# A change to a kernel

A Trainium2 kernel in raw Bass. Each change is traced through the code before it is run; then its result is given, and at the end why.

## The inputs

From the reference program:

~~~python
D_MODEL = 1024
BATCH = 1
SEQ = 512
DEPTH = 2
HEAD_DIM = 64
MLA_HEADS = 8
MLA_NOPE = 64
MLA_ROPE = 32
MLA_V = 64
MLA_Q_LORA = 384
MLA_KV_LORA = 256
ROPE_THETA = 10000.0
SWA_HEADS = 8
SWA_KV_HEADS = 2
SWA_WINDOW = 128
REL_BUCKETS = 32
REL_MAX_DIST = 128
FOX_HEADS = 16
D_FF = 4 * D_MODEL
D_PLE = 256
BLOCK_Q = 128
DN_ALPHA = (2 * DEPTH) ** 0.25
DN_BETA = (8 * DEPTH) ** -0.25
NORM_EPS = 1e-5
NEG_INF = -1e30
N_EVEN = (DEPTH + 1) // 2
N_ODD = DEPTH // 2
EVEN_SPLIT = (MLA_Q_LORA, MLA_KV_LORA, MLA_ROPE, SWA_HEADS * HEAD_DIM,
              SWA_KV_HEADS * HEAD_DIM, SWA_KV_HEADS * HEAD_DIM)
EVEN_IN = MLA_Q_LORA + MLA_KV_LORA + MLA_ROPE + (SWA_HEADS + 2 * SWA_KV_HEADS) * HEAD_DIM
EVEN_MIX = MLA_HEADS * MLA_V + SWA_HEADS * HEAD_DIM
ODD_SPLIT = (FOX_HEADS * HEAD_DIM, FOX_HEADS * HEAD_DIM, FOX_HEADS * HEAD_DIM, FOX_HEADS)
ODD_IN = 3 * FOX_HEADS * HEAD_DIM + FOX_HEADS
ODD_MIX = FOX_HEADS * HEAD_DIM
DEPTH_2 = 1
GLA_HEADS = 4
GLA_DK = 64
def setup_inputs(seed=0):
    out = dict(first_inputs(seed))
    for name, value in second_inputs(seed + 1).items():
        if name != "x":
            out[name + "_2"] = value
    return out
def setup_inputs(seed=0):
    import zlib
    import numpy as np
    out = dict(_drawn_inputs(seed))
    spreads = {}
    factors = {'ev_q_norm': 8.0,
     'ev_kv_norm': 8.0,
     'ev_sinks': 32.602,
     'ple_b_gate': 7.487,
     'b_gate_2': 8.0,
     'gla_norm_g_2': 7.882,
     'norm2_g_2': 4.797,
     'norm_f_g_2': 22.575,
     'rel_bias': 3.003}
    for name, (base, spread) in spreads.items():
        noise = np.random.default_rng([zlib.crc32(name.encode()), seed]).standard_normal(out[name].shape)
        drawn = base * np.exp(spread * noise) if base else spread * noise
        out[name] = __import__('jax').numpy.asarray(drawn.astype(out[name].dtype))
    for name, factor in factors.items():
        out[name] = (out[name] * factor).astype(out[name].dtype)
    return out
~~~

## The kernel

This version passes the check below. Parts that the changes do not touch are left out, as marked.

~~~python
from contextlib import ExitStack
import numpy as np
import concourse.bass as bass
from concourse import mybir
F32 = mybir.dt.float32
F32R = mybir.dt.float32r
ALU = mybir.AluOpType
ACT = mybir.ActivationFunctionType
P = 128
S = 512
T = S // P
D = 1024
# ... lines 13 to 16 left out
WS = 2
DEPTH = 2
ALPHA = (2 * DEPTH) ** 0.25
LN_EPS, RMS_EPS = 1e-5, 1e-6
BIG = 1e30
HD = 64
MLA_H, SWA_H, FOX_H = 8, 8, 16
ROPE = 32
MLA_SCALE = (HD + ROPE) ** -0.5
Q_LORA, KV_LORA = 384, 256
BUCKETS, MAX_DIST, WINDOW = 32, 128, 128
D_FF, D_FF2 = 4096, 2816
HT_TILES = D_FF // P
PLE_K = 2
GLA_H, DK, DV, GCH = 4, 64, 128, 64
NCH = S // GCH
RANK = 16
GATE_NORM = 16.0
STAGES = [("cq", 4), ("ckv", 4), ("qs", 4), ("kn", 1), ("uq", 3), ("vm", 1), ("out0", 8),
          ("up0", 32), ("down0", 32), ("ple0", 10),
          ("fox", 24), ("out1", 8), ("up1", 32), ("down1", 32), ("ple1", 10),
          ("gla", 24), ("out2", 8), ("ffn", 44), ("down2", 22)]
FIRST, CHUNKS = {}, 0
for _name, _n in STAGES:
    FIRST[_name] = CHUNKS
    CHUNKS += _n
CAUSAL_AT = [0, 128, 384, 768]
WINDOW_AT = [0, 128, 384, 640]
CAUSAL_S = [(0, 0), (2, 0), (0, 128), (1, 0)]
WINDOW_S = [(0, 0), (0, 128), (1, 0), (1, 256)]
CAUSAL_ORDER = [(3, 1), (0, 3), (2, 3), (1, 4)]
WINDOW_ORDER = [(0, 2), (1, 2), (2, 4), (3, 4)]
CAUSAL_T = [0, 512, 1024, 896]
WINDOW_T = [0, 256, 512, 768]
LATENTS = (3, 4, 0, 1, 2)
CONST_ALL = 16 * 10
E_FIRST = 6
E_FOX = 12
FOX0 = 16
SPLIT_K = 3
HALVES = (slice(0, S // 2), slice(S // 2, S))
def ready_parts(b, k, half):
    base = KD + (KD + SPLIT_K) * b
    return base + (half * SPLIT_K + k + 1 if k < SPLIT_K else SPLIT_K + k + 1)
def kind_of(h):
    return "mla" if h < MLA_H else "swa" if h < FOX0 else "fox"
def block_order(kind):
    return WINDOW_ORDER if kind == "swa" else CAUSAL_ORDER
def item_slot(h):
    return h % 2 if h < MLA_H else h // 2 % 2
def prob_slots(h):
    return 3 if h < FOX0 else 4
def staged_count(h):
    if h < MLA_H:
        return h
    pair = (h - MLA_H) // 2
    if h < FOX0:
        return MLA_H + 1 + (0, 2, 3, 4)[pair]
    return MLA_H + 5 + 2 * ((h - FOX0) // 2 + 1)
# ... lines 76 to 81 stand in the diff
    j = (h - MLA_H) // 2
    return j + 4 * (h % 2)
def out_tile(h):
    return h // 2 if h < FOX0 else (h - FOX0) // 2
class Order:
    def __init__(self, engine, sem):
        self.engine, self.sem, self.n, self.extra = engine, sem, 0, 0
    def __call__(self, instruction):
        self.n += 1
        instruction.then_inc(self.sem, 1)
        self.engine.wait_ge(self.sem, self.n + self.extra)
    def mark(self, instruction):
        self.n += 1
        instruction.then_inc(self.sem, 1)
    def settled(self):
        self.engine.wait_ge(self.sem, self.n + self.extra)
    def stand(self):
        self.n += 1
        self.engine.sem_inc(self.sem, 1)
def over_chunks(engine, a, b, body):
    n = (b - a) // RAW
    if n > 1:
        with engine.Fori(0, n) as i:
            for j in range(a, a + RAW):
                body(i, j)
    elif n:
        for j in range(a, a + RAW):
            body(0, j)
    for j in range(a + n * RAW, b):
        body(0, j)
def program(nc, d, out):
    ctx = ExitStack()
    with ctx:
        def sb(name, shape, dt=F32, at=ctx):
            return at.enter_context(nc.sbuf_tensor(name, shape, dt))
        def sem(name):
            return ctx.enter_context(nc.semaphore(name))
        X = sb("X", [P, T, D])
        XTH = sb("XTH", [P, KD, S], F32R)
        XTL = sb("XTL", [P, KD, S], F32R)
        RW = sb("RW", [P, RAW, CHUNK])
        WH = sb("WH", [P, WS, CHUNK], F32R)
        WL = sb("WL", [P, WS, CHUNK], F32R)
        IDENT = sb("IDENT", [P, P])
        MASKROW = sb("MASKROW", [P, S])
        CHUNKTRI = sb("CHUNKTRI", [P, P])
        IDENT_R = sb("IDENT_R", [P, P], F32R)
        TRI_R = sb("TRI_R", [P, P], F32R)
        CHUNKTRI_R = sb("CHUNKTRI_R", [P, P], F32R)
        IDLE = sb("IDLE", [P, P], F32R)
        ZERO = sb("ZERO", [P, P], F32R)
        SPARE = sb("SPARE", [P, 64])
        EPS = sb("EPS", [P, 2])
        GAINS = sb("GAINS", [P, 7, KD])
        BIASES = sb("BIASES", [P, 4, KD])
        ONE = sb("ONE", [P, 1])
        MV = sb("MV", [P, T, 2])
        STD = sb("STD", [P, T])
        RSTD = sb("RSTD", [P, T])
# ... lines 141 to 144 left out
        PS = ctx.enter_context(nc.psum_tensor("PS", [P, 8, S], F32))
        PSF = PS[:, :, :].rearrange("p b n -> p (b n)")
# ... lines 147 to 179 left out
        PTH = sb("PTH", [P, 2, 1280], F32R, at=attend)
        PTL = sb("PTL", [P, 2, 1280], F32R, at=attend)
# ... lines 182 to 335 left out
        normed = sem("normalised")
        last_normed = sem("last_normalised")
        turned = sem("probs_turned")
        pt_hi = sem("probs_hi")
        pt_lo = sem("probs_lo")
# ... lines 341 to 404 left out
        def _(sp):
            def load(i, j):
                if j >= RAW:
                    sp.wait_ge(lo_split, j - RAW + 1 + RAW * i)
                sp.dma_start(RW[:, j % RAW, :], d["stream"][RAW * i + j]).then_inc(landed[j % RAW], 16)
            sp.dma_start(RW[:, 0, 0:UNIT], d["stream"][0][:, 0:UNIT]).then_inc(half_landed, 16)
            sp.dma_start(RW[:, 0, UNIT:], d["stream"][0][:, UNIT:]).then_inc(landed[0], 16)
            for j in range(1, RAW):
                if j >= 2:
                    sp.wait_ge(xs_landed[j - 2], 16)
                load(0, j)
            def load_row(h):
                if h == FOX0:
                    sp.wait_ge(rows_stored, 16)
                if h >= FOX0 + 2:
                    sp.wait_ge(masked, 4 * (h - 1))
                src = d["gate_rows"][h - FOX0:h - FOX0 + 1, :].to_broadcast([P, S])
                sp.dma_start(BC[:, h % 2, :], src).then_inc(bc_landed[h % 2], 16)
            over_chunks(sp, RAW, FIRST["fox"] + 19, load)
            load_row(FOX0)
            load_row(FOX0 + 1)
            over_chunks(sp, FIRST["fox"] + 19, FIRST["out1"] + RAW, load)
            for h in range(FOX0 + 2, FOX0 + FOX_H):
                load_row(h)
            over_chunks(sp, FIRST["out1"] + RAW, CHUNKS, load)
            ends = [(t, slice(0, D)) for t in range(T - 1)] + [(T - 1, half) for half in OUT_HALVES]
            for j, (t, w) in enumerate(ends):
                sp.wait_ge(y_ready, Y_BASE[7] + j + 1)
                sp.dma_start(out[:, t, w], X[:, t, w]).then_inc(out_stored, 16)
            sp.wait_ge(out_stored, 16 * len(ends))
        @block.gpsimd
        def _(pool):
            own = Order(pool, pool_own)
            def cut(i, j, b=None):
                pool.wait_ge(landed[j % RAW], 16 * (j // RAW + 1) + 16 * i)
                if j >= WS:
                    pool.wait_ge(chunk_used, j - WS + 1 + RAW * i)
                pool.sem_inc(hi_split, 1)
                pool.tensor_scalar(WH[:, j % WS, :], RW[:, j % RAW, :], 1.0, 1.0,
                                   ALU.mult, ALU.mult).then_inc(hi_split, 1)
                pool.wait_ge(hi_split, 2 * (j + 1) + 2 * RAW * i)
                if b is not None:
                    pool.wait_ge(xt_ready, ready_parts(b, SPLIT_K - 1, 0))
                pool.tensor_tensor(WL[:, j % WS, :], RW[:, j % RAW, :], WH[:, j % WS, :].bitcast(F32),
                                   ALU.subtract).then_inc(lo_split, 1)
            def stage(hi, lo, src, done):
                own(pool.tensor_scalar(hi, src, 1.0, 1.0, ALU.mult, ALU.mult))
                pool.tensor_tensor(lo, src, hi.bitcast(F32), ALU.subtract).then_inc(done, 1)
            def stage_mla(h):
                s = h % 2
                stage(AQH[0:96, s, :], AQL[0:96, s, :], QM[0:96, h, :], staged)
            def stage_pair(s, q, k):
                stage(AQH[:, s, :], AQL[:, s, :], q, staged)
                stage(AKH[:, s, :], AKL[:, s, :], k, staged)
            def stage_queries(s, q):
                stage(AQH[:, s, :], AQL[:, s, :], q, staged)
            def stage_values(s, v):
                stage(AVH[:, s, :, :], AVL[:, s, :, :], v, vstaged)
            def normalise(h):
                kind, s = kind_of(h), h % prob_slots(h)
                pool.wait_ge(summed, h + 1)
                at = (WINDOW_AT + [896]) if kind == "swa" else (CAUSAL_AT + [1280])
# ... lines 467 to 472 stand in the diff
                w = slice(UNIT * half, UNIT * (half + 1))
                pool.wait_ge(here, 16)
                pool.tensor_scalar(WH[:, 0, w], RW[:, 0, w], 1.0, 1.0, ALU.mult, ALU.mult).then_inc(hi_split, 1)
                pool.wait_ge(hi_split, half + 1)
                pool.tensor_tensor(WL[:, 0, w], RW[:, 0, w], WH[:, 0, w].bitcast(F32),
                                   ALU.subtract).then_inc(done, 1)
            cut(0, 1)
            pool.wait_ge(hi_split, 6)
            pool.tensor_tensor(WL[:, 0, :], RW[:, 2, :], WH[:, 0, :].bitcast(F32),
                               ALU.subtract).then_inc(lo_split, 1)
            cut(0, 3)
            over_chunks(pool, RAW, FIRST["out0"], cut)
            pool.wait_ge(plain_out, 4)
            pool.wait_ge(first_staged, 1)
            stage_mla(1)
            pool.wait_ge(plain_out, 5)
            stage_values(0, VM[:, :, 0:P])
            normalise(0)
            pool.wait_ge(scored, 4)
            pool.wait_ge(queries_summed, 1)
            stage_mla(2)
            for s in range(15):
                h = s + 3
                if h < MLA_H:
                    pool.wait_ge(scored, 4 * (h - 1))
                    if h == 4:
                        pool.wait_ge(evac, E_FIRST)
                    stage_mla(h)
                    if h == 3:
                        cut(0, FIRST["out0"])
                elif h % 2 == 0 and h < FOX0:
                    pool.wait_ge(scored, 28 if h == MLA_H else 4 * (h - 2))
                    if h < MLA_H + 4:
                        stage_pair(h // 2 % 2, QS[:, (h - MLA_H) // 2, :], KS[:, :])
                    else:
                        stage_queries(h // 2 % 2, QS[:, (h - MLA_H) // 2, :])
                normalise(s + 1)
                p = (s + 1) // 2
                if s % 2 and p < 6:
                    if p >= 2:
                        pool.wait_ge(o_ready, 2 * p - 2)
                    stage_values(p % 2, VM[:, :, p * P:(p + 1) * P] if p < 4 else VS[:, :, :])
            c = FIRST["fox"] + 16
            def cut_stages(a, ends, z):
                for b, name in ends:
                    over_chunks(pool, a, FIRST[name] + 1, cut)
                    cut(0, FIRST[name] + 1, b)
                    a = FIRST[name] + 2
                over_chunks(pool, a, z, cut)
            cut_stages(FIRST["out0"] + WS - 1, ((0, "up0"), (1, "ple0"), (2, "fox")), c + 3)
            pool.wait_ge(evac, E_FOX - 3)
            stage(AQH[:, 0, :], AQL[:, 0, :], QF[:, 0, :], staged)
            cut(0, c + 3)
            stage(AKH[:, 0, :], AKL[:, 0, :], KF[:, 0, :], staged)
            cut(0, c + 4)
            stage(AQH[:, 1, :], AQL[:, 1, :], QF[:, 1, :], staged)
            cut(0, c + 5)
            stage(AKH[:, 1, :], AKL[:, 1, :], KF[:, 1, :], staged)
# ... lines 531 to 549 left out
        def _(pe):
# ... lines 551 to 594 left out
            def features(c, bank, r=0, freed=None, steps=None):
                columns, k_tiles = (0, P, 2 * P, 3 * P), KD
                for k in range(k_tiles):
# ... lines 598 to 600 left out
                    for m, col in enumerate(columns):
# ... lines 602 to 642 left out
            def wide_end(c, a, b, parts_ready=None):
                chunk(c)
                for t in (0, 1):
                    wide_tile(t, c, *a, False, False)
                if parts_ready:
                    pe.wait_ge(hs_ready, parts_ready)
                for t in range(T):
                    if t >= 2:
                        x = wide_tile(t, c, *a, False, False)
                        if t == T - 1:
                            x.then_inc(chunk_used, 1)
                    if t == 0:
                        h, l = b
                        pe.wait_ge(hi_split, 2 * (c + 2))
                        for n in range(2):
                            w = slice(UNIT * n, UNIT * (n + 1))
                            mm(PS[:, n, :], h[:, 0:P], WH[:, (c + 1) % WS, w], False, False)
                            mm(PS[:, n, :], l[:, 0:P], WH[:, (c + 1) % WS, w], False, False)
                        chunk(c + 1)
                        for n in range(2):
                            w = slice(UNIT * n, UNIT * (n + 1))
                            x = mm(PS[:, n, :], h[:, 0:P], WL[:, (c + 1) % WS, w], False, True)
                    else:
                        x = wide_tile(t, c + 1, *b, False, True)
                    x.then_inc(*((tile_done, 1) if t < T - 1 else (chunk_used, 1)))
            def outward(c, heads):
                for k in range(KD - 2):
                    wide(c + k, 0, XTH[:, k, :], XTL[:, k, :], k == 0,
                         late=(o_lo, heads) if k == 0 else None)
                wide_end(c + KD - 2, *((XTH[:, k, :], XTL[:, k, :]) for k in (KD - 2, KD - 1)))
            def qk(h):
                kind, s = kind_of(h), item_slot(h)
                if h:
                    pe.wait_ge(staged, staged_count(h))
                else:
                    pe.wait_ge(first_staged, 1)
                    pe.wait_ge(keys_lo, 4)
                if h:
                    pe.wait_ge(masked, 4 * h)
                a = 0 if kind == "mla" else HD * (h % 2)
                rows = slice(a, a + (96 if kind == "mla" else HD))
                for step, (i, _) in enumerate(block_order(kind)):
                    k0 = max(0, i - 1) * P if kind == "swa" else 0
                    n = (i + 1) * P - k0
                    bank, col = (WINDOW_S if kind == "swa" else CAUSAL_S)[i]
                    q = slice(i * P, (i + 1) * P)
                    o = PS[:, bank, col:col + n]
                    if kind == "mla":
                        kh, kl = KMH[rows, h, 0:n], key_lo(h)[rows, 0, 0:n]
                    else:
                        kh, kl = AKH[rows, s, k0:k0 + n], AKL[rows, s, k0:k0 + n]
                    x = mm3(o, AQH[rows, s, q], AQL[rows, s, q], kh, kl, True, kind != "fox")
                    if kind != "fox":
                        x.then_inc(scored, 1)
                    elif step % 2:
                        for j, _ in CAUSAL_ORDER[step - 1:step + 1]:
                            bank, col = CAUSAL_S[j]
                            diagonal = slice(col + j * P, col + (j + 1) * P)
                            x = mm(PS[:, bank, diagonal], IDENT_R[:, :], TRI_R[:, :], False, True)
# ... lines 702 to 717 stand in the diff
                        x = pe.transpose(PSF[:, o:o + P], probs(h)[:, p:p + P], IDENT[:, :])
                x.then_inc(turned, 1)
# ... lines 720 to 737 stand in the diff
                                PTH[:, s, p], PTL[:, s, p], kb == 0, kb == 3)
                x.then_inc(o_ready, 1)
            def attend(first):
                last = first + 15
                if first == 0:
                    occupy(3, 8)
                for h in range(first, last + 1):
                    if h + 2 <= last:
                        qk(h + 2)
                    if h == FOX0:
                        pe.wait_ge(evac, E_FOX)
                    elif h == 0:
                        pe.wait_ge(plain_out, 6)
                        pe.wait_ge(late_rotated, 1)
                    if h == first + 1:
                        if first == 0:
                            pe.wait_ge(plain_out, 7)
                            pe.wait_ge(evac, 5)
                        occupy(7, 5)
                    turn(h)
                    if h > first:
                        pv(h - 1)
                pv(last)
            def turn_tile(b, t):
                add, kind, n = BOUND[b]
                if kind and t < T - 1:
                    pe.wait_ge(centred, 3 * n + t + 1)
                elif kind:
                    pe.wait_ge(last_centred, n + 1)
                else:
                    pe.wait_ge(y_ready, Y_BASE[b] + t + 1)
                if not add and t == 0:
                    pe.wait_ge(emb_z, 16 if kind else 8)
                elif not add and t >= 2:
                    pe.wait_ge(yt_copied, 5 * b + t - 1)
                src = YN[:, t, :] if kind == "rms" else X[:, t, :]
                for k in range(KD):
                    o = turned_at(b, t) + P * k
                    x = pe.transpose(PSF[:, o:o + P], src[:, k * P:(k + 1) * P], IDENT[:, :])
                x.then_inc(x_turned, 1)
            def boundary(b, c, embed=None):
                add, kind, n = BOUND[b]
                if kind and not add:
                    pe.wait_ge(emb_z, 16)
                    occupy(4, 8)
                    pe.wait_ge(var_ready, 4 * n + T)
                    for bank in range(T):
                        clear(bank)
                turn_tile(b, 0)
                turn_tile(b, 1)
                if embed:
                    pe.wait_ge(yt_copied, 5 * b + 1)
                    embed(0)
                    embed(1)
                    turn_tile(b, 2)
                    pe.wait_ge(yt_copied, 5 * b + 2)
                    embed(2)
                    turn_tile(b, T - 1)
# ... lines 796 to 1102 left out
            def gates(_):
                pe.wait_ge(gla_prep, 2)
                for t in range(T):
                    x = mm(PSF[:, 2 * P * t:2 * P * (t + 1)], PAT[0:RANK + 1, t * P:(t + 1) * P],
# ... lines 1107 to 1196 left out
        def _(ve):
            own = Order(ve, ve_own)
            M, A, SUB, MAX, MIN = ALU.mult, ALU.add, ALU.subtract, ALU.max, ALU.min
# ... lines 1200 to 1206 left out
            for k in range(2):
                ve.wait_ge(xt_hi, k + 1)
                ve.tensor_tensor(XTL[:, k, :], XS[:, k, :], XTH[:, k, :].bitcast(F32), SUB).then_inc(xt_ready, 1)
            for j in range(1, 4):
                w = slice(2 * j, 2 * j + 2)
                ve.wait_ge(xt_hi, j + 2)
                ve.tensor_tensor(XTL[:, w, :], XS[:, w, :], XTH[:, w, :].bitcast(F32), SUB).then_inc(xt_ready, 2)
# ... lines 1214 to 1254 left out
            for n, f in enumerate(LATENTS):
# ... lines 1256 to 1260 left out
                ve.scalar_tensor_tensor(CTL[:, f, :], PS[:, 2 + n, :], GAIN[:, f:f + 1],
                                        CTH[:, f, :].bitcast(F32), M, SUB).then_inc(lat_lo, 1)
            ve.wait_ge(k_turned_hi, 1)
            ve.tensor_tensor(key_lo(0)[HD:96, 0, :], ROT[HD:96, 2, :], KMH[HD:96, 0, :].bitcast(F32),
                             SUB).then_inc(k_turned_lo, 1)
            for e in range(2):
                ve.wait_ge(plain_out, 1 + e)
                for m in range(0, T, 2):
                    h = 2 * m + e
                    ve.tensor_tensor(key_lo(h, 3)[0:HD, 0::2, :], PS[HD * e:HD * (e + 1), m:m + 2, :],
                                     KMH[0:HD, h:h + 3:2, :].bitcast(F32), SUB).then_inc(keys_lo, 1)
# ... lines 1272 to 1274 left out
            def rope(h, n, done):
                b, hs = slice(4 + h % 4, 4 + h % 4 + n), slice(h, h + n)
                own.mark(ve.scalar_tensor_tensor(turned_part(h, n), PS[96:P, b, :], -MLA_SCALE,
                                                 spread(rope_s, n), M, M))
                ve.scalar_tensor_tensor(QM[HD:96, hs, :], PS[HD:96, b, :], -MLA_SCALE, spread(rope_k, n),
                                        M, M).then_inc(done, 1)
                own.settled()
            def rope_sum(h, n):
                q = QM[HD:96, h:h + n, :]
                return ve.tensor_tensor(q, q, turned_part(h, n), A)
            ve.wait_ge(queries_out, 1)
            ve.wait_ge(k_turned_lo, 1)
            rope(0, 4, evac)
            ve.wait_ge(evac, 4)
            own(rope_sum(0, 2))
            ve.wait_ge(plain_out, 4)
            own(ve.tensor_copy(AQH[0:96, 0, :], QM[0:96, 0, :]))
            ve.tensor_tensor(AQL[0:96, 0, :], QM[0:96, 0, :], AQH[0:96, 0, :].bitcast(F32),
                             SUB).then_inc(first_staged, 1)
            rope_sum(2, 2).then_inc(queries_summed, 1)
            ve.wait_ge(queries_summed, 1)
            def sums(h):
                kind, s = kind_of(h), h % prob_slots(h)
                ve.wait_ge(expd, 4 * (h + 1))
                if kind == "swa":
                    ve.wait_ge(sunk, h - 7)
                    own(ve.tensor_tensor(SM[:, s, :], SM[:, s, :], ES[:, s, :], A))
                ve.reciprocal(SM[:, s, :], SM[:, s, :]).then_inc(summed, 1)
            def mask(h):
                kind, s = kind_of(h), h % prob_slots(h)
                if h >= FOX0 + 4:
                    ve.wait_ge(turned, h - 3)
                elif h >= 3:
                    ve.wait_ge(turned, min(h - 2, FOX0))
                if kind == "fox":
                    ve.wait_ge(bc_landed[h % 2], 16 * ((h - FOX0) // 2 + 1))
                for i, in_bank in block_order(kind):
                    n = min(i + 1, 2) * P if kind == "swa" else (i + 1) * P
                    at = (WINDOW_AT if kind == "swa" else CAUSAL_AT)[i]
                    bank, col = (WINDOW_S if kind == "swa" else CAUSAL_S)[i]
                    init = 3e38
                    if kind == "mla":
                        other = MASKROW[:, S - n:S]
                    elif kind == "swa":
                        g = swa_head(h)
                        other, init = BIAS[:, g, 2 * P - n:2 * P], NSINK[:, g:g + 1]
                    else:
                        other = BC[:, h % 2, 0:n]
                    ve.wait_ge(scored, 4 * h + in_bank)
                    x = ve.tensor_tensor_reduce(out=probs(h)[:, at:at + n], in0=PS[:, bank, col:col + n],
                                                in1=other, scale=1.0, scalar=init, op0=A, op1=MIN,
                                                accum_out=MN[:, s, i:i + 1])
                    x.then_inc(masked, 1)
            def exp_bias(h):
                if h >= FOX0:
                    s = h % prob_slots(h)
                    ve.wait_ge(masked, 4 * (h + 1))
                    cq = CTOK[:, :, h - FOX0:h - FOX0 + 1]
                    nb, mn = (v[:, s, :].unsqueeze(2) for v in (NB, MN))
# ... lines 1334 to 1343 stand in the diff
                ve.tensor_tensor(XTL[rows, tile, :], PS[rows, 6 + h % 2, :],
                                 XTH[rows, tile, :].bitcast(F32), SUB).then_inc(o_lo, 1)
            def attend(first):
                last = first + 15
                mask(first)
                exp_bias(first)
                if first == 0:
                    sums(first)
                    ve.wait_ge(chunk_used, FIRST["out0"])
                    rope(4, 2, late_rotated)
                mask(first + 1)
                exp_bias(first + 1)
                if first == 0:
                    rope(6, 2, evac)
                    ve.wait_ge(evac, 5)
                else:
                    sums(first)
                for h in range(first, last + 1):
                    early = h + 1 < MLA_H or h + 2 >= last
                    if early and h < last:
                        sums(h + 1)
                    if h + 2 <= last:
                        mask(h + 2)
                        exp_bias(h + 2)
                    if not early:
                        sums(h + 1)
                    if h >= first + 2:
                        out_lo(h - 2)
                    probs_lo(h)
                    if h == 0:
                        ve.wait_ge(late_rotated, 1)
                        rope_sum(4, 4).then_inc(evac, 1)
                        ve.wait_ge(evac, E_FIRST)
                out_lo(last - 1)
                out_lo(last)
            attend(0)
            added = [0]
            def affine(n, t):
                if t < T - 1:
                    ve.wait_ge(centred, 3 * n + t + 1)
                else:
                    ve.wait_ge(last_centred, n + 1)
                own(ve.tensor_tensor(X[:, t, :], X[:, t, :], G[:, 0, :], M))
                ve.tensor_tensor(X[:, t, :], X[:, t, :], G[:, 1, :], A).then_inc(y_ready, 1)
            def boundary(b, end, embedding_layer=None):
                add, kind, n = BOUND[b]
                layer = kind == "layer"
                def residual(t):
                    if add:
                        if t < T - 1:
                            ve.wait_ge(tile_done, 3 * added[0] + t + 1)
                        else:
                            ve.wait_ge(chunk_used, end)
                        a = ALPHA if layer else 1.0
                        if layer:
                            sums = PSF[:, D * t:D * (t + 1)]
                            own(ve.scalar_tensor_tensor(sums, X[:, t, :], a, sums, M, A,
                                                        accum_out=MV[:, t, 0:1]))
                            ve.tensor_scalar(MV[:, t, 0:1], MV[:, t, 0:1], -1.0 / D, None,
                                             M).then_inc(var_ready, 1)
                        else:
                            ve.scalar_tensor_tensor(X[:, t, :], X[:, t, :], a, PSF[:, D * t:D * (t + 1)],
# ... lines 1406 to 1410 left out
                def normed_tile(t):
                    x, scale_t, done = X[:, t, :], RSTD[:, t:t + 1], last_centred if t == T - 1 else centred
                    if layer:
                        ve.tensor_scalar(x, PSF[:, D * t:D * (t + 1)], MV[:, t, 0:1], scale_t,
# ... lines 1415 to 1424 left out
                if embedding_layer is not None:
                    ve.wait_ge(emb_hi, embedding_layer + 1)
                    ve.tensor_tensor(EL[:, :, :], ER[:, :, :], EH[:, :, :].bitcast(F32), SUB).then_inc(emb_ready, 1)
                def split(k, ts=slice(0, S)):
# ... lines 1429 to 1435 left out
                    ve.tensor_tensor(XTL[:, k, ts], y, XTH[:, k, ts].bitcast(F32), SUB).then_inc(xt_ready, 1)
# ... lines 1437 to 1509 left out
            def split_tile(k, r=0):
                h = HT[:, k + 2 * r, :]
                own(ve.tensor_copy(HSH[:, k % 2, :], h))
                ve.tensor_tensor(HSL[:, k % 2, :], h, HSH[:, k % 2, :].bitcast(F32), SUB).then_inc(hs_ready, 1)
# ... lines 1514 to 1568 left out
            def pad_parts(hi, lo, src, done):
# ... lines 1570 to 1572 left out
                ve.tensor_tensor(lo[:, :, 0:RANK], src[:, :, :], hi[:, :, 0:RANK].bitcast(F32), SUB).then_inc(done, 1)
# ... lines 1574 to 1586 left out
            ve.scalar_tensor_tensor(LF[:, :], LZ[:, :], 0.0, LA[:, :], MIN, SUB).then_inc(gates_log, 1)
# ... lines 1588 to 1622 left out
            own(ve.tensor_copy(gl, PSF[:, 0:T * 2 * P]))
# ... lines 1624 to 1627 left out
            ve.tensor_tensor(VL[:, :, :], PS[:, 4:8, :], VH[:, :, :].bitcast(F32), SUB).then_inc(evac, 1)
            ve.wait_ge(gla_act, 1)
            own(ve.scalar_tensor_tensor(gl, gl, 0.0, ga, MIN, SUB))
            own(ve.tensor_scalar(gl, gl, 1.0 / GATE_NORM, None, M))
            own(ve.tensor_copy(GLH[:, :, :], GL[:, :, :]))
            ve.tensor_tensor(GLL[:, :, :], GL[:, :, :], GLH[:, :, :].bitcast(F32), SUB).then_inc(gla_prep, 1)
# ... lines 1634 to 1637 left out
            ve.tensor_tensor(by_chunk(KK[:, :, :]), ends.to_broadcast([P, 2, NCH, GCH]),
                             by_chunk(BT[:, :, :]), SUB).then_inc(gla_prep, 1)
            for n, (o, src) in enumerate(((QI, QG), (KI, KG))):
# ... lines 1641 to 1643 left out
            def operands(t):
# ... lines 1645 to 1647 left out
                ve.tensor_tensor(KIL[:, :, :], KI[:, :, w], KIH[:, :, :].bitcast(F32), SUB)
                ve.tensor_tensor(QIL[:, :, :], QI[:, :, w], QIH[:, :, :].bitcast(F32), SUB).then_inc(gla_ops, 1)
            def cut_scores(t):
# ... lines 1651 to 1658 left out
                ve.tensor_tensor(KTL[:, :], PS[:, 5, 2 * P:4 * P], KTH[:, :].bitcast(F32), SUB)
                own.settled()
                ve.tensor_tensor(SML[:, :], SMF[:, :], SMH[:, :].bitcast(F32), SUB).then_inc(gla_cut, 1)
                if t < T - 1:
                    ve.wait_ge(gla_parts, t + 1)
            def states(t):
                ve.wait_ge(gla_kv, t + 1)
                for e in range(2):
                    own(ve.tensor_copy(STH[:, e, :, :], ST[:, :, :]))
                    x = ve.tensor_tensor(STL[:, e, :, :], ST[:, :, :], STH[:, e, :, :].bitcast(F32), SUB)
# ... lines 1669 to 1698 left out
            def output_lo(t):
                ve.wait_ge(gla_hi, t + 1)
                w = slice(t * P, (t + 1) * P)
                ve.tensor_tensor(OL[:, :, w], PS[:, turned_bank(t), :].rearrange("p (f n) -> p f n", f=4),
                                 OH[:, :, w].bitcast(F32), SUB).then_inc(out_cut, 1)
# ... lines 1704 to 1724 left out
            def conv_low(f):
                ve.wait_ge(conv_hi, f + 1)
                ve.tensor_tensor(XTL[:, 4 + f, :], CV[:, f, :], XTH[:, 4 + f, :].bitcast(F32), SUB).then_inc(conv_lo, 1)
# ... lines 1728 to 1742 left out
        def _(act):
# ... lines 1744 to 1752 left out
            for k, here in enumerate((xs_half, xs_landed[0])):
                act.wait_ge(here, 16)
                act.copy(XTH[:, k, :], XS[:, k, :]).then_inc(xt_hi, 1)
            for j in range(1, 4):
                w = slice(2 * j, 2 * j + 2)
                act.wait_ge(xs_landed[j], 16)
                act.copy(XTH[:, w, :], XS[:, w, :]).then_inc(xt_hi, 1)
# ... lines 1760 to 1762 left out
            act.copy(WH[:, 0, :], RW[:, 2, :]).then_inc(hi_split, 2)
            load(ONEHOT[:, :], d["onehot"], const_landed)
            load(REL[:, :], d["rel"], const_landed)
            load(IDENT[:, :], d["ident"], const_landed)
            load(MASKROW[:, :], d["maskrow"], const_landed)
            load(CHUNKTRI[:, :], d["chunktri"], const_landed)
            load(ROPET[:, :], d["rope"], const_landed)
            load(GAIN[:, :], d["gains"], const_landed)
            load(GAINS[:, :, :], d["gain_cols"], const_landed)
            load(BIASES[:, :, :], d["bias_cols"], const_landed)
            load(SINK[:, :], d["sinks"].to_broadcast([P, SWA_H]), const_landed)
            load(X[:, :, :], d["x"], x_landed)
            act.wait_ge(bias_out, 4)
            act.dma_start(d["bias_rows"], QM[:, :, 0:3 * P]).then_inc(bias_stored, 16)
            act.wait_ge(bias_stored, 16)
            load(BIAS[:, :, :], d["bias_skew"], bias_landed)
            act.wait_ge(k_rotated, 1)
            act.copy(KMH[HD:96, 0, :], ROT[HD:96, 2, :]).then_inc(k_turned_hi, 1)
            act.wait_ge(lat_sq, 1)
            act.activation(CSTD[:, :], CMV[:, :, 1], F.Sqrt, bias=EPS[:, 0:1]).then_inc(lat_std, 1)
            def spread_key(o, i, n):
                return act.copy(o, i.bitcast(F32).unsqueeze(1).to_broadcast([96 - HD, n, S]))
            act.wait_ge(k_turned_hi, 1)
            spread_key(KMH[HD:96, 1:, :], KMH[HD:96, 0, :], MLA_H - 1)
            for n, f in enumerate(LATENTS):
                act.wait_ge(lat_turned, n + 1)
                act.activation(CTH[:, f, :], PS[:, 2 + n, :], F.Copy, scale=GAIN[:, f:f + 1]).then_inc(lat_hi, 1)
            act.wait_ge(chunk_used, FIRST["uq"])
            for e in range(2):
                act.copy(KMH[0:HD, e::2, :], PS[HD * e:HD * (e + 1), 0:4, :]).then_inc(plain_out, 1)
            act.wait_ge(k_turned_lo, 1)
            spread_key(XTH[HD:96, T + 1:, :], key_lo(0)[HD:96, 0, :], T - 1)
            spread_key(XTL[HD:96, T:, :], key_lo(0)[HD:96, 0, :], T).then_inc(plain_out, 1)
            def queries(h, n):
                b = slice(4 + h % 4, 4 + h % 4 + n)
                act.activation(QM[0:HD, h:h + n, :], PS[0:HD, b, :], F.Copy, scale=-MLA_SCALE).then_inc(plain_out, 1)
            act.wait_ge(queries_out, 1)
            queries(0, 4)
            act.wait_ge(values_out, 1)
            act.copy(VM[:, :, :], PS[:, 0:4, :]).then_inc(plain_out, 1)
            def exps(h):
                kind, s = kind_of(h), h % prob_slots(h)
                at = (WINDOW_AT + [896]) if kind == "swa" else (CAUSAL_AT + [1280])
                bias = NB if kind == "fox" else MN
                if kind == "fox":
                    act.wait_ge(biased, h + 1 - FOX0)
                for done, (i, _) in enumerate(block_order(kind)):
                    if kind != "fox":
                        act.wait_ge(masked, 4 * h + done + 1)
                    p = probs(h)[:, at[i]:at[i + 1]]
                    act.activation(p, p, F.Exp, bias=bias[:, s, i:i + 1], scale=-1.0,
                                   accum_out=SM[:, s, i:i + 1]).then_inc(expd, 1)
                if kind == "swa":
                    g = swa_head(h)
                    act.activation(ES[:, s, :], MN[:, s, :], F.Exp, bias=SINK[:, g:g + 1]).then_inc(sunk, 1)
            def normalise_last(h):
                if h < MLA_H:
                    act.wait_ge(summed, h + 1)
                    p = probs(h)[:, CAUSAL_AT[T - 1]:1280]
# ... lines 1822 to 1832 stand in the diff
                act.copy(XTH[rows, tile, :], PS[rows, 6 + h % 2, :]).then_inc(o_hi, 1)
            def attend(first):
                last = first + 15
                exps(first)
                if first == 0:
                    normalise_last(first)
                    act.wait_ge(chunk_used, FIRST["out0"])
                    queries(4, 2)
                exps(first + 1)
                if first == 0:
                    queries(6, 2)
                else:
                    act.wait_ge(chunk_used, FIRST["fox"] + 24)
                    act.copy(VF[:, :, UNIT:], PS[:, 4:8, :]).then_inc(evac, 1)
                for h in range(first, last + 1):
                    if h >= first + 2:
                        out_hi(h - 2)
                    normalise_last(h + 1)
                    probs_hi(h)
                    if h + 2 <= last:
                        exps(h + 2)
                out_hi(last - 1)
                out_hi(last)
            attend(0)
            def vectors(b):
                n = BOUND[b][2]
                load(G[:, 0, :], d["gain_rows"][n:n + 1, :].to_broadcast([P, D]), vec_landed)
                if BOUND[b][1] == "layer":
                    load(G[:, 1, :], d["bias_vecs"][n:n + 1, :].to_broadcast([P, D]), vec_landed)
            def boundary(b):
                add, kind, n = BOUND[b]
                layer = kind == "layer"
                def deviation(t):
                    act.wait_ge(var_ready, 4 * n + t + 1)
                    if layer:
                        own(act.activation(YN[:, t, :], PSF[:, D * t:D * (t + 1)], F.Square,
                                           bias=MV[:, t, 0:1], accum_out=MV[:, t, 1:2]))
                    else:
                        own(act.activation(YN[:, t, :], X[:, t, :], F.Square, accum_out=MV[:, t, 1:2]))
                    act.activation(STD[:, t:t + 1], MV[:, t, 1:2], F.Sqrt, scale=1.0 / D,
                                   bias=EPS[:, 0 if layer else 1:1 if layer else 2]).then_inc(std_ready, 1)
                def copy_out(t, ks=slice(0, KD)):
                    act.wait_ge(x_turned, 4 * b + t + 1)
                    o = turned_at(b, t)
                    src = PSF[:, o:o + D].rearrange("p (k n) -> p k n", k=KD)
                    act.copy(YT[:, ks, t * P:(t + 1) * P], src[:, ks, :]).then_inc(yt_copied, 1)
                def features_ready(k, ts=slice(0, S)):
                    y = YT[:, k, ts]
                    if layer:
                        x = act.activation(y, y, F.Identity, bias=BIASES[:, n, k:k + 1],
                                           scale=GAINS[:, n, k:k + 1])
                    else:
                        x = act.activation(y, y, F.Copy, scale=GAINS[:, n, k:k + 1])
                    if k >= SPLIT_K:
                        own(x)
                        x = act.copy(XTH[:, k, ts], y)
                    x.then_inc(yt_ready, 1)
                if kind and b in (0, 3, 5, 7):
                    act.activation(SPARE[:, 0:1], EPS[:, 0:1], F.Sqrt)
# ... lines 1892 to 1917 left out
            def embedding_inputs(layer, tiles_split):
# ... lines 1919 to 1922 left out
                act.copy(EH[:, :, :], ER[:, :, :]).then_inc(emb_hi, 1)
# ... lines 1924 to 1973 left out
            def copy_banks(o, chunks):
                act.wait_ge(chunk_used, chunks)
                for m in range(4):
                    act.copy(o[:, m, :], PS[:, m, :]).then_inc(mix_out, 1)
            def query_parts(t):
# ... lines 1979 to 1981 left out
                for e in range(2):
                    k = slice(GCH * e, GCH * (e + 1))
                    act.copy(QEH[:, e, :, k], QIH[:, :, k].bitcast(F32))
                    x = act.copy(QEL[:, e, :, k], QIL[:, :, k].bitcast(F32))
                x.then_inc(gla_parts, 1)
            def output_out(t):
                act.wait_ge(gla_out, t + 1)
                act.copy(OT[:, t, :], PS[:, 6, :]).then_inc(out_copied, 1)
# ... lines 1990 to 1992 left out
            def output_hi(t):
                act.wait_ge(out_turned, t + 1)
                act.copy(OH[:, :, t * P:(t + 1) * P],
# ... lines 1996 to 2019 left out
            for f in range(T):
                act.wait_ge(conv_done, f + 1)
                act.copy(XTH[:, 4 + f, :], CV[:, f, :]).then_inc(conv_hi, 1)
# ... lines 2023 to 2136 left out
~~~

## The check

Each version is built for the chip and then run in the instruction-level simulator with its race detector on. The run must end, and the outputs must be finite and agree with the reference within bounds. A version can fail by a data race, a semaphore race, a deadlock, NaN or inf, wrong values, a read of memory that it has not written, or a refusal by the build. The simulator fills memory that was never written with NaN and refuses most reads of bytes that still belong to an earlier tile.

## Change 1, to the kernel above

~~~diff
--- before.py
+++ after.py
@@ -76,6 +76,17 @@
 def vstaged_count(h):
     pair = h // 2
     return min(pair + 1, 6) if h < FOX0 else pair - 1
+def closes(h):
+    return h % 16 == 15
+def normed_count(h, i):
+    return h + 1 + 3 * (h // 16) + (i if closes(h) else 0)
+def parts_count(h, part):
+    return h + 1 + h // 16 + (part if closes(h) else 0)
+def first_part(h):
+    return WINDOW_T[1] if kind_of(h) == "swa" else CAUSAL_T[1]
+def turned_parts(h):
+    n = 896 if kind_of(h) == "swa" else 1280
+    return [(0, first_part(h)), (first_part(h), n)] if closes(h) else [(0, n)]
 def turned_col(h):
     return 0 if h % 16 == 14 else 3 * S
 def swa_head(h):
@@ -467,6 +478,8 @@
                 for i in range(T - 1 if kind == "mla" else T):
                     p = probs(h)[:, at[i]:at[i + 1]]
                     x = pool.tensor_scalar(p, p, SM[:, s, i:i + 1], 1.0, ALU.mult, ALU.mult)
+                    if closes(h) and i < T - 1:
+                        x.then_inc(normed, 1)
                 x.then_inc(normed, 1)
             own(pool.memset(ONE[:, :], 1.0))
             for half, (here, done) in enumerate(((half_landed, half_lo), (landed[0], lo_split))):
@@ -702,16 +715,18 @@
                             x.then_inc(scored, 1)
             def turn(h):
                 window = kind_of(h) == "swa"
-                pe.wait_ge(normed, h + 1)
+                pe.wait_ge(normed, normed_count(h, 0))
                 if h < MLA_H:
                     pe.wait_ge(last_normed, h + 1)
                 if h % 16 == 14:
                     pe.wait_ge(masked, 4 * (h + 2))
                 elif h:
-                    pe.wait_ge(pt_lo, h - 1 if h % 16 == 15 else h)
+                    pe.wait_ge(pt_lo, parts_count(h - 2, 0) if closes(h) else parts_count(h - 1, 1))
                 at, to = (WINDOW_AT, WINDOW_T) if window else (CAUSAL_AT, CAUSAL_T)
                 for i in range(T):
                     k0 = max(0, i - 1) if window else 0
+                    if i and closes(h):
+                        pe.wait_ge(normed, normed_count(h, i))
                     for kb in range(k0, i + 1):
                         o = turned_col(h) + to[kb] + P * (i - kb)
                         p = at[i] + P * (kb - k0)
@@ -720,18 +735,22 @@
             def pv(h):
                 window = kind_of(h) == "swa"
                 s, v, bank = h % 2, h // 2 % 2, 6 + h % 2
-                pe.wait_ge(pt_lo, h + 1)
+                pe.wait_ge(pt_lo, parts_count(h, 0))
                 pe.wait_ge(vstaged, vstaged_count(h))
                 if h >= 2:
                     pe.wait_ge(o_lo, h - 1)
                 if window:
                     for kb in (0, 2, 1, 3):
+                        if kb == 2 and closes(h):
+                            pe.wait_ge(pt_lo, parts_count(h, 1))
                         n = min(2, T - kb) * P
                         p = slice(WINDOW_T[kb], WINDOW_T[kb] + n)
                         x = mm3(PS[:, bank, kb * P:kb * P + n], AVH[:, v, kb, :], AVL[:, v, kb, :],
                                 PTH[:, s, p], PTL[:, s, p], kb == 0, kb == 3)
                 else:
                     for kb in range(T):
+                        if kb == 1 and closes(h):
+                            pe.wait_ge(pt_lo, parts_count(h, 1))
                         n = S - kb * P
                         p = slice(CAUSAL_T[kb], CAUSAL_T[kb] + n)
                         x = mm3(PS[:, bank, kb * P:S], AVH[:, v, kb, :], AVL[:, v, kb, :],
@@ -1334,10 +1353,11 @@
                     own(ve.tensor_tensor(nb, mn, cq, SUB))
                     ve.tensor_tensor(nb, nb, cq, A).then_inc(biased, 1)
             def probs_lo(h):
-                n = 896 if kind_of(h) == "swa" else 1280
-                ve.wait_ge(pt_hi, h + 1)
-                ve.tensor_tensor(PTL[:, h % 2, 0:n], PSF[:, turned_col(h):turned_col(h) + n],
-                                 PTH[:, h % 2, 0:n].bitcast(F32), SUB).then_inc(pt_lo, 1)
+                o = turned_col(h)
+                for part, (a, n) in enumerate(turned_parts(h)):
+                    ve.wait_ge(pt_hi, parts_count(h, part))
+                    ve.tensor_tensor(PTL[:, h % 2, a:n], PSF[:, o + a:o + n],
+                                     PTH[:, h % 2, a:n].bitcast(F32), SUB).then_inc(pt_lo, 1)
             def out_lo(h):
                 rows, tile = slice(HD * (h % 2), HD * (h % 2 + 1)), out_tile(h)
                 ve.wait_ge(o_hi, h + 1)
@@ -1822,11 +1842,12 @@
                     act.activation(p, p, F.Copy,
                                    scale=SM[:, h % prob_slots(h), T - 1:T]).then_inc(last_normed, 1)
             def probs_hi(h):
-                n = 896 if kind_of(h) == "swa" else 1280
+                o = turned_col(h)
                 act.wait_ge(turned, h + 1)
                 if h >= 2:
                     act.wait_ge(o_ready, h - 1)
-                act.copy(PTH[:, h % 2, 0:n], PSF[:, turned_col(h):turned_col(h) + n]).then_inc(pt_hi, 1)
+                for a, n in turned_parts(h):
+                    act.copy(PTH[:, h % 2, a:n], PSF[:, o + a:o + n]).then_inc(pt_hi, 1)
             def out_hi(h):
                 rows, tile = slice(HD * (h % 2), HD * (h % 2 + 1)), out_tile(h)
                 act.wait_ge(o_ready, h + 1)
~~~

### Trace

1. The diff, hunk by hunk.
 - Helpers: `closes`, `normed_count`, `parts_count`, `first_part` and `turned_parts`. They give semaphore targets and column ranges.
 - Pool `normalise`: extra increments of `normed` for heads 15 and 31.
 - PE `turn`: new targets on `normed` and `pt_lo`, plus a `normed` wait before blocks i = 1..3 of a closing head. It writes PSF from `turned_col(h)`.
 - PE `pv`: `pt_lo` is waited in two stages. It reads PTH/PTL and writes bank 6 + h%2.
 - DVE `probs_lo`: one subtraction per part. It reads PSF and PTH, writes PTL and increments `pt_lo`.
 - ACT `probs_hi`: one copy per part. It reads PSF, writes PTH and increments `pt_hi`.

2. `normed` count. Heads 0..14 give one increment each, so 15. Head 15 is "swa", so its loop runs i = 0..3: `if closes(h) and i < T - 1` adds for i = 0, 1, 2, and the trailing `x.then_inc(normed, 1)` serves i = 3, giving 16, 17, 18, 19. `normed_count(15, 0)` = 15 + 1 + 0 + 0 = 16, and i = 3 gives 19. Head 16: 17 + 3 = 20, which matches. Head 30: 34. Head 31: 35..38, with `normed_count(31, 3)` = 32 + 3 + 3 = 38. Does x carry two increments on one instruction? No: i = 3 is excluded in the loop, and non-closing heads skip the new line.

3. Does PE read a block before its normalisation? In `turn(15)`, block i = 0 follows normed >= 16, and i = 1, 2, 3 follow 17, 18, 19. WINDOW_AT = [0, 128, 384, 640] with end 896. Block 1 reads 128..383, block 2 reads 384..639 and block 3 reads 640..895. Each equals the slice that pool scales as `at[i]:at[i+1]`. Head 31 has 0, 128, 384, 768, 1280 and fits the same way. While PE transposes block 0, pool writes from column 128 onward, which is disjoint SBUF.

4. `pt_hi` and `pt_lo` counts. Heads 0..14 give 15. Head 15 gives 16 and 17: `parts_count(15, 0)` = 16, `parts_count(15, 1)` = 17. Head 16: 17 + 1 = 18. Head 31: 33 and 34. In `turn`, h = 1 waits `parts_count(0, 1)` = 1; h = 15 waits `parts_count(13, 0)` = 14, the old h - 1; h = 16 waits 17; h = 31 waits `parts_count(29, 0)` = 31, which is 29's increment (29 + 1 + 1). h = 14 and h = 30 use `masked`, 64 and 128, as before. The counts close.

5. Does a deadlock arise? On PE, `turn(15)` runs before `pv(14)` and needs normed 19. Pool reaches `normalise(15)` at s = 14, needing summed 16. DVE issues `sums(15)` at h = 14, since h + 2 >= last makes `early` true, before `probs_lo(14)`. It needs expd 64, which ACT gives from `exps(15)` at its h = 13. ACT's `probs_hi(15)` waits turned 16 and o_ready 14, and `pv(13)` follows `turn(14)`. No cycle appears in these lines.

6. Part ranges for pv. Head 15: parts (0, 256) and (256, 896). kb = 0 reads WINDOW_T[0] = 0..255, inside part 0. Before kb = 2 (512..767) pt_lo >= 17 is awaited, and kb = 1 and 3 come after it. Head 31: parts (0, 512) and (512, 1280). kb = 0 reads 0..511, and kb = 1 (CAUSAL_T 512) follows the wait. PTL and PTH are fully written across the two parts. PTH part 0 is not overwritten by the part 1 copy.

7. PSUM reads in the split. `turned_col(15)` = 1536, and each bank is 512 fp32, so bank 3 = 1536..2047 and bank 4 = 2048..2559. ACT issues two copies back to back: PSF 1536..1791, then PSF 1792..2431. The second touches bank 3 columns 256..511 and bank 4. Nothing is waited between them. DVE does `ve.wait_ge(pt_hi, parts_count(15, 0))`, value 16, which is reached when ACT's first copy completes. DVE then reads PSF 1536..1791, in bank 3 on all 128 partitions.

8. Question: does anything keep DVE's part 0 read apart from ACT's part 1 read? DVE waits only for pt_hi 16, not 17. ACT waits for nothing from DVE between parts. They therefore run side by side in bank 3, all four quadrants. The Trainium skill on PSUM says any two of TensorE, ScalarE and VectorE on one bank and quadrant at once collide, read against read included and disjoint columns included, with an error raised and wrong data returned. The addresses being disjoint does not help.

9. Could DVE be late enough to miss ACT's copy? Before `probs_lo(15)` DVE has `out_lo(13)` and `probs_lo(14)`, both dependent on earlier ACT work. `out_lo(13)` waits for `out_hi(13)`, and ACT issues that just before `probs_hi(15)`, so DVE can be free by the time part 0 finishes. Whatever the timing, no semaphore orders the pair.

10. Does head 31 share this? Its parts split at 512: part 0 is 1536..2047, exactly bank 3, and part 1 is 2048..2815, banks 4 and 5. DVE in bank 3 and ACT in bank 4 onward are disjoint, so only the window head is exposed.

11. Does the earlier code allow such overlaps elsewhere in view? Before, DVE read the region only after the single ACT copy completed. The key copies (`KMH` on rows HD*e, DVE on the other e) and `queries` against `rope` overlap in banks but on different quadrants, 0..63 against 64..127. The latents go bank by bank. Those neighbours do not have the bank 3 pattern.

12. PE against these readers: `pv(15)` starting at pt_lo 16 writes bank 7 (6 + 1), while bank 3 and bank 4 are being read. Later writes to bank 3 by `outward` follow the pt_lo >= 17 wait inside `pv(15)`. `turn(15)` writes bank 3 onward after pt_lo 14, when head 13's reads are over, while head 14 uses banks 0 and 1. These close.

13. Left-out lines may also wait on `normed`, `pt_hi` or `pt_lo`; nothing printed shows one, so no verdict rests on them.

14. Weighing: the counts, block coverage and progress hold. The one fault is the split at column 256 for head 15, which puts ACT's second copy and DVE's first subtraction in bank 3 with no order between them. The forecast is a PSUM bank conflict reported as a data race. The remaining doubt is whether the detector counts two reads.

Verdict before the run: it fails with a data race (chance of passing: 14 in 100).

### Result

The version failed with a data race.

~~~text
PsumBankConflict: PSUM bank conflict (core 0): DVE READ(PS) and the earlier Activation READ(PS) both use PSUM bank 3, partitions 0-31, and nothing orders them: the earlier instruction is Activation instruction #151 and engine DVE is only synchronized with Activation instructions through #150.
Prior Instruction I-11335 : ACT TensorCopy out=[dt.float32r@PTH_set+1536:[[2560, 128], [1, 640]]] in=[dt.float32@PS_set+1792:[[4096, 128], [1, 640]]]  update:S[probs_hi]++1
Current Instruction I-9396 : DVE TensorTensor wait:S[probs_hi]>=16 out=[dt.float32r@PTL_set+1280:[[2560, 128], [1, 256]]] in=[dt.float32@PS_set+1536:[[4096, 128], [1, 256]], dt.float32@PTH_set+1280:[[2560, 128], [1, 256]]] op=AluOpType.subtract  update:S[probs_lo]++1
~~~

## Trying a fix

Steps 7 and 8 found this fault: PS_set+1536 is DVE's part 0 and PS_set+1792 is ACT's part 1, both in bank 3, with only probs_hi>=16 awaited. The cut must fall on the bank boundary, `WINDOW_T[2]` = 512; ordering the reads would undo the overlap.

~~~diff
--- before.py
+++ after.py
@@ -84,5 +84,5 @@
     return h + 1 + h // 16 + (part if closes(h) else 0)
 def first_part(h):
-    return WINDOW_T[1] if kind_of(h) == "swa" else CAUSAL_T[1]
+    return WINDOW_T[2] if kind_of(h) == "swa" else CAUSAL_T[1]
 def turned_parts(h):
     n = 896 if kind_of(h) == "swa" else 1280
~~~

Head 15's first part becomes 1536..2047, exactly bank 3, and its second 2048..2431, inside bank 4, so the two readers never share a bank. `pv` uses columns 0..255 for kb = 0 and waits for the second part before kb = 2, whose columns start at 512. Every semaphore count stays the same. The remaining risk is a later fault the stop hid, such as a left-out wait on `normed` or `pt_lo`, or head 31's path. Chance of passing: 87 in 100.

The patched version passed the check.

The run confirms that a cut at 512 removes the conflict and that no second fault was hidden behind it in the simulator; the patched version was not run on a chip. The patch cures the fault and adds no wait. It gives up part of the overlap: head 15's first part grows from 256 to 512 columns, so DVE's first subtraction follows a larger copy. Head 31 already splits at 512 and needs no mending.

## Why change 1 failed

The deciding rule is on the Trainium skill's PSUM page: two engines on one bank and quadrant at once collide, even when both read and the columns are disjoint. Before the change, head 15 had one copy and one subtraction, and the `pt_hi` wait put the second after the whole of the first.

A chip would be harmed if the two reads overlap in time: by that page, `PSUM_COLLISION` and mostly wrong read data.

The trace in hindsight. The forecast was right, and steps 7 and 8 decided it.

The recount bears out steps 2 and 4: `normed` goes through 16..19 and 35..38, `pt_hi` through 16, 17 and 33, 34.

The failing run settles the doubt of step 14: the checker does count two reads. Step 10's clearance of head 31 fits the patched version, which leaves that head's split at 512 and passes. Step 11 rests partly on latent lines that are left out, and step 12 on the unprinted `wide_tile`; neither bears on the verdict.

To carry over. When one PSUM copy is split into parts that another engine follows part by part, turn each cut into a bank number: where the parts share a quadrant, a cut inside a bank lets the two engines read that bank at once, even at disjoint columns, unless a wait orders the two reads.
